# A change to a kernel

A Trainium2 kernel in Tile for eight cores. Each change is traced through the code before it is run; then its result is given, and at the end why.

## The inputs

From the reference program:

~~~python
D_MODEL = 1024
BATCH = 1
SEQ = 2048
DEPTH = 1
D_RNN = D_MODEL
H_R = 16
DH_R = D_RNN // H_R
RG_C = 8.0
CONV_W = 4
D_M = D_MODEL
H_M = 4
DH_M = D_M // H_M
CHUNK = 128
IN_SIZES = [D_RNN, D_RNN, D_M, D_M, D_M, H_M, H_M, D_MODEL, D_MODEL]
D_IN = sum(IN_SIZES)
EPS = 1e-6
kernel_name = "hybrid_rglru_mlstm_gated_block"
_drawn_inputs = setup_float32
def setup_float32(seed: int = 0) -> dict:
    key = jax.random.key(0)
    ks = jax.random.split(key, 24)
    L = DEPTH
    nrm = lambda k, shape, scale: jax.random.normal(k, shape, jnp.float32) * scale
    u = jax.random.uniform(ks[9], (L, D_RNN), jnp.float32, minval=0.9, maxval=0.999)
    s = u ** (1.0 / RG_C)
    rg_lambda = jnp.log(s) - jnp.log1p(-s)
    ml_b_f = jnp.broadcast_to(jnp.linspace(3.0, 6.0, H_M, dtype=jnp.float32), (L, H_M)) + nrm(ks[16], (L, H_M), 0.01)
    return {
        "x": nrm(ks[0], (BATCH, SEQ, D_MODEL), 1.0),
        "g_pre": 1.0 + nrm(ks[1], (L, D_MODEL), 0.05),
        "w_in": nrm(ks[2], (L, D_MODEL, D_IN), D_MODEL ** -0.5),
        "rg_conv_w": nrm(ks[3], (L, CONV_W, D_RNN), CONV_W ** -0.5),
        "rg_conv_b": nrm(ks[4], (L, D_RNN), 0.02),
        "rg_w_a": nrm(ks[5], (L, H_R, DH_R, DH_R), DH_R ** -0.5),
        "rg_b_a": nrm(ks[6], (L, D_RNN), 0.02),
        "rg_w_x": nrm(ks[7], (L, H_R, DH_R, DH_R), DH_R ** -0.5),
        "rg_b_x": nrm(ks[8], (L, D_RNN), 0.02),
        "rg_lambda": rg_lambda,
        "ml_conv_w": nrm(ks[10], (L, CONV_W, D_M), CONV_W ** -0.5),
        "ml_conv_b": nrm(ks[11], (L, D_M), 0.02),
        "ml_w_q": nrm(ks[12], (L, H_M, DH_M, DH_M), DH_M ** -0.5),
        "ml_w_k": nrm(ks[13], (L, H_M, DH_M, DH_M), DH_M ** -0.5),
        "ml_w_v": nrm(ks[14], (L, H_M, DH_M, DH_M), DH_M ** -0.5),
        "ml_b_i": nrm(ks[15], (L, H_M), 0.1),
        "ml_b_f": ml_b_f,
        "ml_norm_g": 1.0 + nrm(ks[17], (L, D_M), 0.05),
        "ml_skip": 1.0 + nrm(ks[18], (L, D_M), 0.05),
        "w_branch_r": nrm(ks[19], (L, D_RNN, D_MODEL), D_RNN ** -0.5),
        "w_branch_m": nrm(ks[20], (L, D_M, D_MODEL), D_M ** -0.5),
        "w_out": nrm(ks[21], (L, D_MODEL, D_MODEL), D_MODEL ** -0.5),
        "g_post": 1.0 + nrm(ks[22], (L, D_MODEL), 0.05),
    }
def setup_float32(seed=0):
    import zlib
    import numpy as np
    out = dict(_drawn_inputs(seed))
    spreads = {}
    factors = {'rg_b_a': 54.384,
     'rg_b_x': 48.522,
     'ml_conv_b': 3.142,
     'ml_b_i': 64.0,
     'ml_skip': 3.763,
     'ml_norm_g': 4.118}
    for name, (base, spread) in spreads.items():
        noise = np.random.default_rng([zlib.crc32(name.encode()), seed]).standard_normal(out[name].shape)
        drawn = base * np.exp(spread * noise) if base else spread * noise
        out[name] = __import__('jax').numpy.asarray(drawn.astype(out[name].dtype))
    for name, factor in factors.items():
        out[name] = (out[name] * factor).astype(out[name].dtype)
    return out
def setup_inputs():
    return {k: jnp.asarray(v).astype(jnp.bfloat16) for k, v in setup_float32(0).items()}
~~~

## The kernel

This version passes the check below.

~~~python
import contextlib
import ml_dtypes
import numpy as np
from concourse import bass, mybir
from concourse.libnrt import PhysicalAddress, get_dma_mask_from_physical, logical_to_physical_core_id
HEADS = ("core_b", "hbm")
def input_shard_spec():
    vec = (None, HEADS)
    return {
        "rg_conv_w": (None, None, HEADS),
        "rg_conv_b": vec,
        "rg_w_a": (None, HEADS, None, None),
        "rg_b_a": vec,
        "rg_w_x": (None, HEADS, None, None),
        "rg_b_x": vec,
        "rg_lambda": vec,
        "ml_conv_w": (None, None, HEADS),
        "ml_conv_b": vec,
        "ml_w_q": (None, HEADS, None, None),
        "ml_w_k": (None, HEADS, None, None),
        "ml_w_v": (None, HEADS, None, None),
        "ml_norm_g": vec,
        "ml_skip": vec,
    }
EPS = 1e-6
G8 = [list(range(8))]
def kernel(tc, ins, outs):
    nc = tc.nc
    bf, f32 = mybir.dt.bfloat16, mybir.dt.float32
    ACT = mybir.ActivationFunctionType
    OP = mybir.AluOpType
    AX = mybir.AxisListType
    out = outs[0]
    pid = nc.sync.partition_id()
    half = pid // 4
    head = pid % 4
    eye = np.eye(128, dtype=np.float32)
    tri = np.triu(np.ones((128, 128), np.float32))
    cons_np = np.concatenate([eye, tri, np.ones((128, 128), np.float32)], axis=1)
    fl = np.zeros((8, 128, 8), np.float32)
    for r in range(8):
        fl[r, :, 0] = r // 4
        fl[r, :, 1 + r % 4] = 1.0
    cons_d = nc.inline_tensor(cons_np, name="cons_tab")
    consb_d = nc.inline_tensor(np.concatenate([eye, tri], axis=1).astype(ml_dtypes.bfloat16), name="consb_tab")
    flag_d = nc.inline_tensor(fl.reshape(8 * 128, 8), name="flag_tab")
    x = ins["x"]
    w_in = ins["w_in"]
    def wseg(off, n):
        return w_in[0, :, bass.ds(off, n)].rearrange("(k p) c -> p k c", p=128)
    with contextlib.ExitStack() as es:
        P = es.enter_context(tc.sbuf_pool(name="per", bufs=1))
        wk = es.enter_context(tc.sbuf_pool(name="wk", bufs=2))
        ps = es.enter_context(tc.psum_pool(name="ps", bufs=4))
        pf = es.enter_context(tc.psum_pool(name="pf", bufs=2))
        pt = es.enter_context(tc.psum_pool(name="pt", bufs=2))
        def T(shape, dt, name, tag=None):
            return P.tile(shape, dt, name=name, tag=tag or name)
        def mmps(name="mm"):
            return ps.tile([128, 512], f32, name=name, tag="mm")
        def flps(name="fl"):
            return pf.tile([128, 512], f32, name=name, tag="fl")
        consb = T([128, 256], bf, "consb")
        nc.scalar.dma_start(out=consb[:], in_=consb_d[:, :])
        idb, trib = consb[:, 0:128], consb[:, 128:256]
        grow = T([8, 128], bf, "grow")
        nc.scalar.dma_start(out=grow[:], in_=ins["g_pre"][0, :].rearrange("(k p) -> k p", p=128))
        w_if8 = T([128, 8, 8], bf, "w_if8")
        nc.scalar.dma_start(out=w_if8[:], in_=w_in[0, :, 5120:5128].rearrange("(k p) c -> p k c", p=128))
        bif8 = T([128, 2, 4], bf, "bif8")
        nc.scalar.dma_start(out=bif8[:, 0, :], in_=ins["ml_b_i"][0, :].partition_broadcast(128))
        nc.scalar.dma_start(out=bif8[:, 1, :], in_=ins["ml_b_f"][0, :].partition_broadcast(128))
        xall = T([128, 8, 1024], bf, "xall", "b16c")
        xh = T([16, 1024], bf, "xh", "kw")
        flag = T([128, 8], f32, "flag")
        w_o = T([128, 8, 258], bf, "w_o", "wB")
        w_mx = T([128, 8, 256], bf, "w_mx", "wA")
        w_rx = T([128, 8, 256], bf, "w_rx", "wC")
        def load_x(i):
            nc.sync.dma_start(out=xall[:, i, :], in_=x[0, bass.ds(half * 1024 + i * 128, 128), :])
        for i in range(3):
            load_x(i)
        nc.sync.dma_start(out=flag[:], in_=flag_d[bass.ds(pid * 128, 128), :])
        nc.sync.dma_start(out=w_o[:, :, 0:256], in_=wseg(4096 + head * 256, 256))
        load_x(3)
        nc.sync.dma_start(out=xh[:], in_=x[0, bass.ds(half * 1008, 16), :])
        nc.sync.dma_start(out=w_rx[:], in_=wseg(head * 256, 256))
        for i in range(4, 8):
            load_x(i)
        prow = T([15, 256], bf, "prow")
        nc.sync.dma_start(out=prow[0:4, :], in_=ins["rg_conv_w"][0, :, :])
        nc.sync.dma_start(out=prow[4:8, :], in_=ins["ml_conv_w"][0, :, :])
        for r, n in enumerate(["rg_conv_b", "rg_b_a", "rg_b_x", "rg_lambda", "ml_conv_b", "ml_norm_g", "ml_skip"]):
            nc.sync.dma_start(out=prow[8 + r:9 + r, :], in_=ins[n][:, :])
        xo = T([128, 2, 1024], bf, "xo")
        for t in range(2):
            nc.sync.dma_start(out=xo[:, t, :], in_=x[0, bass.ds(t * 1024 + pid * 128, 128), :])
        cons = T([128, 384], f32, "cons")
        nc.sync.dma_start(out=cons[:], in_=cons_d[:, :])
        nc.sync.dma_start(out=w_mx[:], in_=wseg(2048 + head * 256, 256))
        w_qkv = {}
        for n in ("ml_w_k", "ml_w_v", "ml_w_q"):
            w_qkv[n] = T([128, 2, 256], bf, n)
            nc.sync.dma_start(out=w_qkv[n][:], in_=ins[n][0, 0, :, :].rearrange("(k p) e -> p k e", p=128))
        w_ga = T([128, 2, 2, 128], bf, "w_ga")
        nc.vector.memset(w_ga[:], 0.0)
        for g, n in enumerate(("rg_w_a", "rg_w_x")):
            for b in range(2):
                nc.sync.dma_start(out=w_ga[b * 64:(b + 1) * 64, g, :, b * 64:(b + 1) * 64], in_=ins[n][0, b::2, :, :].rearrange("m i j -> i m j"))
        w_rz = T([128, 8, 256], bf, "w_rz", "wC")
        nc.sync.dma_start(out=w_rz[:], in_=wseg(1024 + head * 256, 256))
        w_g = []
        for gi in range(2):
            w = T([128, 8, 1024], bf, "w_g%d" % gi, "big%d" % gi)
            for k in range(0, 8, 4):
                nc.sync.dma_start(out=w[:, k:k + 4, :], in_=w_in[0, k * 128:(k + 4) * 128, 5128 + gi * 1024:6152 + gi * 1024].rearrange("(k p) c -> p k c", p=128))
            w_g.append(w)
        w_mz = T([128, 8, 256], bf, "w_mz", "wB")
        nc.sync.dma_start(out=w_mz[:], in_=wseg(3072 + head * 256, 256))
        def load_big(n, tag):
            w = T([128, 8, 1024], bf, n, tag)
            for k in range(0, 8, 4):
                nc.sync.dma_start(out=w[:, k:k + 4, :], in_=ins[n][0, k * 128:(k + 4) * 128, :].rearrange("(k p) c -> p k c", p=128))
            return w
        idf, tri_f, ones_f = cons[:, 0:128], cons[:, 128:256], cons[:, 256:384]
        nbig = T([128, 1], f32, "nbig")
        nc.vector.memset(nbig[:], -1e30)
        mhalf = T([128, 4], f32, "mhalf")
        nc.vector.memset(mhalf[:], -0.5)
        gt = pt.tile([128, 8], bf, name="gt", tag="tr")
        nc.tensor.transpose(out=gt[:], in_=grow[:], identity=idb[0:8, 0:8])
        warm = flps("warm")
        for _ in range(18):
            nc.tensor.matmul(warm[:, 0:256], lhsT=idb, rhs=consb[:], start=True, stop=True)
        gcol = T([128, 8], f32, "gcol")
        nc.vector.tensor_copy(gcol[:], gt[:])
        xT = T([128, 8, 1024], bf, "xT", "b16a")
        xTh = T([128, 8, 3], bf, "xTh")
        xTo = T([128, 8, 256], bf, "xTo")
        junk = T([128, 1024], bf, "junk", "q1")
        def norm_T(src, n, dst, scale_extra=None, cols=slice(0, 128)):
            ss = wk.tile([128, 1], f32, name="ss", tag="ss", bufs=4)
            xs = wk.tile([128, 1024], bf, name="xs", tag="xs", bufs=3)
            nc.scalar.activation(junk[:n, :], src, ACT.Square, scale=1.0 / 32, accum_out=ss[:n, :])
            rs = wk.tile([128, 1], f32, name="rs", tag="rs", bufs=4)
            nc.gpsimd.tensor_scalar(ss[:n, :], ss[:n, :], EPS, None, OP.add)
            nc.gpsimd.tensor_tensor(rs[:n, :], ss[:n, :], mhalf[:n, 0:1], OP.pow)
            if scale_extra is None:
                nc.vector.tensor_scalar(xs[:n, :], src, rs[:n, :], None, OP.mult)
            else:
                nc.vector.tensor_scalar(xs[:n, :], src, rs[:n, :], scale_extra, OP.mult, OP.mult)
            tp = pt.tile([128, 8, 128], bf, name="tp", tag="tr")
            for k in range(8):
                nc.tensor.transpose(out=tp[:, k, 0:n], in_=xs[:n, k * 128:(k + 1) * 128], identity=idb[:n, :n])
            w = cols.stop - cols.start
            nc.vector.tensor_tensor(dst, tp[:, :, cols], gcol[:].unsqueeze(2).to_broadcast([128, 8, w]), OP.mult)
        wsel = wk.tile([128, 8, 2, 4], f32, name="wsel", tag="wsel", bufs=1)
        bif = T([128, 2], f32, "bif")
        to = T([128, 8, 256], bf, "to")
        pre = T([128, 2, 8], f32, "pre")
        def ogate(i):
            p = mmps()
            for k in range(8):
                nc.tensor.matmul(p[:, 0:258], lhsT=xT[:, k, i * 128:(i + 1) * 128], rhs=w_o[:, k, :], start=(k == 0), stop=(k == 7))
            nc.scalar.activation(to[:, i, :], p[:, 0:256], ACT.Tanh, scale=0.5)
            nc.vector.tensor_copy(pre[:, :, i], p[:, 256:258])
        par = T([128, 32], f32, "par")
        parv = par[:].rearrange("p (m r) -> p m r", m=2)
        def pv(mt, r):
            return par[:, mt * 16 + r:mt * 16 + r + 1]
        def diags(row, name, scale):
            dg = T([128, 2, 4, 128], bf, name, name)
            for mt in range(2):
                for wi in range(4):
                    scale(dg[:, mt, wi, :], idb, pv(mt, row + wi))
            return dg
        def proj(w, nh, mt, get=flps):
            p = get()
            for k in range(8):
                nc.tensor.matmul(p[:], lhsT=w[:, k, mt * 128:(mt + 1) * 128], rhs=xT[:, k, nh * 512:(nh + 1) * 512], start=(k == 0), stop=(k == 7))
            return p
        def proj_halo(w, dst, o=0):
            for mt in range(2):
                p = flps()
                for k in range(8):
                    nc.tensor.matmul(p[:, 0:3], lhsT=w[:, k, mt * 128:(mt + 1) * 128], rhs=xTh[:, k, :], start=(k == 0), stop=(k == 7))
                nc.vector.tensor_copy(dst[:, mt, o:o + 3], p[:, 0:3])
        def conv_in(w, d, nh, cp, o=0):
            for mt in range(2):
                p = proj(w, nh, mt)
                cp(d[:, mt, o + 3 + nh * 512:o + 3 + (nh + 1) * 512], p[:])
        rx = T([128, 2, 1028], bf, "rx", "rx")
        mx = T([128, 2, 1028], bf, "mx", "mx")
        def log_sig(dst, src, n):
            t_ = wk.tile([128, 10], f32, name="lab", tag="lab")
            nc.scalar.activation(t_[:, 0:n], src, ACT.Abs)
            nc.scalar.activation(t_[:, 0:n], t_[:, 0:n], ACT.Exp, scale=-1.0)
            nc.scalar.activation(t_[:, 0:n], t_[:, 0:n], ACT.Ln, bias=1.0)
            nc.vector.tensor_scalar(dst, src, 0.0, None, OP.min)
            nc.vector.tensor_tensor(dst, dst, t_[:, 0:n], OP.subtract)
        rg2 = T([128, 4, 2, 1024], bf, "rg2", "b16b")
        u, iu, hs = rg2[:, 0], rg2[:, 1], rg2[:, 2]
        y_r = rg2[:, 3].rearrange("p m (s j) -> p (m s j)", j=128).rearrange("p (s m j) -> p s m j", s=8, m=2)
        rg1 = T([128, 4, 2, 1024], bf, "rg1", "b16c")
        aa = rg1[:, 0:2].rearrange("p a m j -> p (a m j)").bitcast(f32).rearrange("p (m j) -> p m j", m=2)
        b2, sz_r = rg1[:, 2], rg1[:, 3]
        tmp2 = rg1[:, 3].rearrange("p m (b j) -> p (m b) j", b=2)
        def conv_r(mt, nh):
            sl = slice(nh * 512, (nh + 1) * 512)
            acc = aa[:, mt, sl]
            t1, t3 = tmp2[:, 2 * mt, :], tmp2[:, 2 * mt + 1, :]
            tap = lambda wi: rx[:, mt, nh * 512 + wi + 1:nh * 512 + wi + 513]
            nc.gpsimd.tensor_tensor(t1, tap(1), pv(mt, 1).to_broadcast([128, 512]), OP.mult)
            nc.scalar.mul(t3, tap(3), pv(mt, 3))
            nc.vector.tensor_scalar(acc, tap(0), pv(mt, 0), pv(mt, 8), OP.mult, OP.add)
            nc.vector.scalar_tensor_tensor(acc, tap(2), pv(mt, 2), acc, OP.mult, OP.add)
            nc.gpsimd.tensor_tensor(t1, t1, t3, OP.add)
            nc.vector.tensor_tensor(u[:, mt, sl], acc, t1, OP.add)
        hba = T([128, 2, 2], f32, "hba")
        s4 = T([128, 3, 2], f32, "s4")
        def rg_gate(mt, nh):
            sl = slice(nh * 512, (nh + 1) * 512)
            pa = mmps()
            nc.tensor.matmul(pa[:], lhsT=w_ga[:, 0, mt, :], rhs=u[:, mt, sl], start=True, stop=True)
            px = mmps()
            nc.tensor.matmul(px[:], lhsT=w_ga[:, 1, mt, :], rhs=u[:, mt, sl], start=True, stop=True)
            tr = wk.tile([128, 512], f32, name="tr", tag="trr")
            tc.keep_in_program_order(nc.scalar.activation(tr[:], pa[:], ACT.Tanh, bias=hba[:, mt, 0:1], scale=0.5))
            tc.keep_in_program_order(nc.scalar.activation(px[:], px[:], ACT.Tanh, bias=hba[:, mt, 1:2], scale=0.5))
            tc.keep_in_program_order(nc.scalar.activation(pa[:], tr[:], ACT.Tanh, bias=s4[:, 2, mt:mt + 1], scale=s4[:, 2, mt:mt + 1]))
            tc.keep_in_program_order(nc.scalar.activation(aa[:, mt, sl], tr[:], ACT.Exp, bias=s4[:, 0, mt:mt + 1], scale=s4[:, 0, mt:mt + 1]))
            a2 = wk.tile([128, 512], bf, name="a2", tag="a2")
            nc.gpsimd.tensor_tensor(a2[:], aa[:, mt, sl], aa[:, mt, sl], OP.mult)
            nc.vector.scalar_tensor_tensor(iu[:, mt, sl], px[:], 1.0, u[:, mt, sl], OP.add, OP.mult)
            nc.vector.scalar_tensor_tensor(b2[:, mt, sl], a2[:], 1.0, pa[:], OP.add, OP.mult)
        with tc.manual_schedule(engines={mybir.EngineType.Pool}):
          for i in range(10):
              if i < 8:
                  norm_T(xall[:, i, :], 128, xT[:, :, i * 128:(i + 1) * 128])
              else:
                  norm_T(xo[:, i - 8, :], 128, xTo[:, :, (i - 8) * 128:(i - 7) * 128])
              if i == 1:
                  nc.vector.tensor_tensor(wsel[:].rearrange("p k t h -> p (k t) h"), w_if8[:].rearrange("p k (t h) -> p (k t) h", t=2), flag[:, 1:5].unsqueeze(1).to_broadcast([128, 16, 4]), OP.mult)
                  with nc.allow_low_precision(reason="one-hot selection"):
                      nc.vector.tensor_reduce(w_o[:, :, 256:258], wsel[:], AX.X, OP.add)
              if i >= 2:
                  ogate(i - 2)
              if i == 3:
                  norm_T(xh[:], 16, xTh[:], scale_extra=flag[0:16, 0:1], cols=slice(13, 16))
              if i == 4:
                  conv_in(w_rx, rx, 0, nc.scalar.copy, 1)
                  proj_halo(w_rx, rx, 1)
              if i == 5:
                  pp = pt.tile([128, 32], bf, name="pp", tag="tr")
                  for mt in range(2):
                      nc.tensor.transpose(out=pp[:, mt * 16:mt * 16 + 15], in_=prow[:, mt * 128:(mt + 1) * 128], identity=idb[0:15, 0:15])
                  nc.vector.tensor_copy(parv[:, :, 0:15], pp[:].rearrange("p (m r) -> p m r", m=2)[:, :, 0:15])
                  nc.vector.tensor_scalar(hba[:], parv[:, :, 9:11], 0.5, None, OP.mult)
                  dg_m = diags(4, "dg_m", nc.scalar.mul)
          conv_in(w_rx, rx, 1, nc.scalar.copy, 1)
        wt = {}
        for n in ("ml_w_k", "ml_w_q"):
            tp = pt.tile([128, 2, 256], bf, name="wtp", tag="tr")
            for ek in range(2):
                for ik in range(2):
                    nc.tensor.transpose(out=tp[:, ek, ik * 128:(ik + 1) * 128], in_=w_qkv[n][:, ik, ek * 128:(ek + 1) * 128], identity=idb)
            wt[n] = wk.tile([128, 2, 256], bf, name="wt", tag="t512")
            nc.vector.tensor_copy(wt[n][:], tp[:])
        pa_ = flps()
        for ik in range(2):
            for ek in range(2):
                nc.tensor.matmul(pa_[:, ik * 256:(ik + 1) * 256], lhsT=wt["ml_w_q"][:, ek, ik * 128:(ik + 1) * 128], rhs=wt["ml_w_k"][:, ek, :], start=(ek == 0), stop=(ek == 1))
        aqk = T([128, 2, 256], bf, "aqk")
        nc.vector.tensor_scalar(aqk[:].rearrange("p k e -> p (k e)"), pa_[:], 1.0 / 16, None, OP.mult)
        bsel = wk.tile([128, 2, 4], f32, name="bsel", tag="bsel", bufs=1)
        nc.vector.tensor_tensor(bsel[:], bif8[:], flag[:, 1:5].unsqueeze(1).to_broadcast([128, 2, 4]), OP.mult)
        nc.vector.tensor_reduce(bif[:], bsel[:], AX.X, OP.add)
        nc.vector.tensor_scalar(pre[:, 0, :], pre[:, 0, :], bif[:, 0:1], None, OP.add)
        lsrc = T([128, 10], f32, "lsrc")
        nc.vector.tensor_copy(lsrc[:, 8:10], parv[:, :, 11])
        nc.vector.tensor_scalar(lsrc[:, 0:8], pre[:, 1, :], bif[:, 1:2], None, OP.add)
        lf = T([128, 10], f32, "lf")
        log_sig(lf[:], lsrc[:], 10)
        for j, m in enumerate((4.0, 8.0, -4.0)):
            nc.vector.tensor_scalar(s4[:, j, :], lf[:, 8:10], m, None, OP.mult)
        for nh in range(2):
            for mt in range(2):
                conv_r(mt, nh)
        fp = pt.tile([128, 512], f32, name="fp", tag="tr")
        nc.tensor.matmul(fp[:, 0:8], lhsT=tri_f, rhs=lf[:, 0:8], start=True, stop=True)
        nc.tensor.matmul(fp[:, 8:16], lhsT=ones_f, rhs=lf[:, 0:8], start=True, stop=True)
        fs = T([128, 16], f32, "fs")
        nc.vector.tensor_copy(fs[:], fp[:, 0:16])
        cum = T([128, 8], f32, "cum")
        nc.vector.tensor_tensor_scan(cum[:], fs[:, 8:16], nbig[:].to_broadcast([128, 8]), 0.0, OP.add, OP.max)
        F = T([128, 8], f32, "F")
        nc.vector.tensor_tensor(F[:], cum[:], fs[:, 8:16], OP.subtract)
        nc.vector.tensor_tensor(F[:], F[:], fs[:, 0:8], OP.add)
        g = T([128, 8], f32, "g")
        nc.vector.tensor_tensor(g[:], pre[:, 0, :], F[:], OP.subtract)
        L = T([128, 1024], f32, "L")
        for nh in range(2):
            gb = pt.tile([128, 512], f32, name="gb", tag="tr")
            for c in range(4):
                nc.tensor.matmul(gb[:, c * 128:(c + 1) * 128], lhsT=g[:, nh * 4 + c:nh * 4 + c + 1].to_broadcast([128, 128]), rhs=idf, start=True, stop=True)
            nc.vector.tensor_tensor_scan(L[:, nh * 512:(nh + 1) * 512], gb[:], nbig[:].to_broadcast([128, 512]), -1e30 if nh == 0 else L[:, 511:512], OP.max, OP.max)
        Lend = T([128, 8], f32, "Lend")
        nc.vector.tensor_copy(Lend[:], L[:].rearrange("p (c j) -> p c j", j=128)[:, :, 127])
        sc = T([128, 2], f32, "sc")
        nc.vector.tensor_tensor(sc[:, 0:1], cum[:, 7:8], L[:, 1023:1024], OP.add)
        nc.vector.tensor_scalar(sc[:, 1:2], L[:, 1023:1024], 0.0, cum[:, 7:8], OP.max, OP.add)
        scr = T([128, 8, 2], f32, "scr")
        with tc.collective(replica_groups=G8, shared_outs=[scr[:]], sems=1) as cc:
            n = cc.remote_dma_broadcast_einops(scr[:], sc[:], remote_sem=cc.sems[0], repeat="R p f -> S p R f")
            cc.wait_inc(cc.sems[0], n, acquire=[scr[:]])
        wg = T([128, 8], f32, "wg")
        nc.vector.tensor_tensor(wg[:], g[:], Lend[:], OP.subtract)
        dec = T([128, 8], f32, "dec")
        nc.vector.tensor_tensor(dec[:, 1:8], Lend[:, 0:7], Lend[:, 1:8], OP.subtract)
        for nh in range(2):
            conv_in(w_mx, mx, nh, nc.vector.tensor_copy)
        proj_halo(w_mx, mx)
        for nh in range(2):
            for mt in range(2):
                rg_gate(mt, nh)
        tc.keep_in_program_order(nc.scalar.activation(wg[:], wg[:], ACT.Exp))
        tc.keep_in_program_order(nc.scalar.activation(dec[:, 1:8], dec[:, 1:8], ACT.Exp))
        c2 = T([128, 2, 1024], bf, "c2", "c2")
        for nh in range(2):
            for mt in range(2):
                p = mmps()
                for wi in range(4):
                    nc.tensor.matmul(p[:], lhsT=dg_m[:, mt, wi, :], rhs=mx[:, mt, nh * 512 + wi:nh * 512 + wi + 512], start=(wi == 0), stop=(wi == 3))
                tc.keep_in_program_order(nc.scalar.activation(c2[:, mt, nh * 512:(nh + 1) * 512], p[:], ACT.Silu, bias=pv(mt, 12)))
        headv = nc.vector.partition_id() % 4
        kw = T([128, 8, 256], bf, "kw", "kw")
        va = T([128, 8, 257], bf, "va")
        nc.vector.memset(va[:, :, 256:257], 1.0)
        Cst = T([128, 8, 2, 257], bf, "Cst")
        def kv(c):
            ct = pt.tile([128, 256], bf, name="ct", tag="tr")
            for k in range(2):
                nc.tensor.transpose(out=ct[:, k * 128:(k + 1) * 128], in_=c2[:, k, c * 128:(c + 1) * 128], identity=idb)
            pk = mmps()
            for k in range(2):
                nc.tensor.matmul(pk[:, 0:256], lhsT=mx[:, k, 3 + c * 128:3 + (c + 1) * 128], rhs=w_qkv["ml_w_v"][:, k, :], start=(k == 0), stop=(k == 1))
            nc.scalar.mul(kw[:, c, :], ct[:], wg[:, c:c + 1])
            nc.scalar.copy(va[:, c, 0:256], pk[:, 0:256])
        def state(c):
            for d in range(2):
                st = mmps("st")
                nc.tensor.matmul(st[:, 0:257], lhsT=kw[:, c, d * 128:(d + 1) * 128], rhs=va[:, c, :], start=True, stop=True)
                if c == 0:
                    nc.vector.tensor_copy(Cst[:, 0, d, :], st[:, 0:257])
                else:
                    nc.vector.scalar_tensor_tensor(Cst[:, c, d, :], Cst[:, c - 1, d, :], dec[:, c:c + 1], st[:, 0:257], OP.mult, OP.add)
        def decay_tables():
            sin = T([128, 2], f32, "sin")
            nc.vector.tensor_scalar(sin[:], scr[:, bass.ds(headv, 1), :].rearrange("p a b -> p (a b)"), flag[:, 0:1], None, OP.mult)
            nc.vector.tensor_scalar(L[:], L[:], sin[:, 1:2], None, OP.max)
            M = L
            enm = T([128, 8], f32, "enm")
            for c in range(8):
                nc.sync.dma_start(out=enm[:, c:c + 1], in_=M[0:1, c * 128:(c + 1) * 128])
            W = T([128, 8, 128], bf, "W", "dg_m")
            EE = rg2[:, 0]
            E1, E2 = EE[:, 0], EE[:, 1]
            nc.vector.memset(E1[:, 0:128], 0.0)
            D1 = rg2[:, 3].rearrange("p m j -> p (m j)").bitcast(f32).rearrange("p (c j) -> p c j", j=128)
            D2 = rg1[:, 3].rearrange("p m j -> p (m j)").bitcast(f32).rearrange("p (c j) -> p c j", j=128)
            Mv = M[:].rearrange("p (c j) -> p c j", j=128)
            nc.gpsimd.tensor_tensor(D1, Mv, g[:].unsqueeze(2).to_broadcast([128, 8, 128]), OP.subtract)
            nc.gpsimd.tensor_tensor(D2[:, 1:8, :], Mv[:, 1:8, :], Lend[:, 0:7].unsqueeze(2).to_broadcast([128, 7, 128]), OP.subtract)
            tc.keep_in_program_order(nc.scalar.activation(W[:], D1, ACT.Exp, scale=-1.0))
            tc.keep_in_program_order(nc.scalar.activation(E1[:, 128:1024].rearrange("p (c j) -> p c j", j=128), D2[:, 1:8, :], ACT.Exp, scale=-1.0))
            tc.keep_in_program_order(nc.scalar.activation(E2, M[:], ACT.Exp, bias=sin[:, 0:1], scale=-1.0))
            nc.vector.tensor_tensor(enm[:], enm[:], F[:], OP.add)
            tc.keep_in_program_order(nc.scalar.activation(enm[:], enm[:], ACT.Exp, scale=-1.0))
            nc.vector.tensor_tensor(W[:], W[:], trib.unsqueeze(1).to_broadcast([128, 8, 128]), OP.min)
            return enm, W, E1, E2
        tg = T([128, 2, 2, 1024], bf, "tg")
        def gate(t, gi, e):
            p = flps()
            for k in range(8):
                nc.tensor.matmul(p[:], lhsT=xTo[:, k, t * 128:(t + 1) * 128], rhs=w_g[gi][:, k, e * 512:(e + 1) * 512], start=(k == 0), stop=(k == 7))
            tc.keep_in_program_order(nc.scalar.activation(tg[:, t, gi, e * 512:(e + 1) * 512], p[:], ACT.Tanh, scale=0.5))
        def gates(t, gi):
            for e in range(2):
                gate(t, gi, e)
        kv(0)
        kv(1)
        for c in range(8):
            state(c)
            if c + 2 < 8:
                kv(c + 2)
            if c == 2:
                gates(0, 0)
        Crv = T([128, 8, 514], bf, "Crv", "Crv")
        with tc.collective(replica_groups=G8, shared_outs=[Crv[:]], sems=1) as cc:
            n = cc.remote_dma_broadcast_einops(Crv[:], Cst[:, 7, :, :].rearrange("p d e -> p (d e)"), remote_sem=cc.sems[0], repeat="R p f -> S p R f")
            cc.wait_inc(cc.sems[0], n, acquire=[Crv[:]])
        qT = T([128, 2, 1024], bf, "qT")
        q1 = T([128, 2, 1024], bf, "q1")
        q2 = T([128, 2, 1024], bf, "q2")
        def qk(nh):
            sl = slice(nh * 512, (nh + 1) * 512)
            for mt in range(2):
                p = mmps()
                for k in range(2):
                    nc.tensor.matmul(p[:], lhsT=aqk[:, k, mt * 128:(mt + 1) * 128], rhs=c2[:, k, sl], start=(k == 0), stop=(k == 1))
                nc.vector.tensor_copy(qT[:, mt, sl], p[:])
        def q12(nh):
            sl = slice(nh * 512, (nh + 1) * 512)
            for mt in range(2):
                nc.vector.tensor_tensor(q1[:, mt, sl], qT[:, mt, sl], E1[:, sl], OP.mult)
                nc.vector.tensor_tensor(q2[:, mt, sl], qT[:, mt, sl], E2[:, sl], OP.mult)
        enm, W, E1, E2 = decay_tables()
        gates(0, 1)
        tc.keep_in_program_order(nc.scalar.activation(b2[:], b2[:], ACT.Sqrt, scale=0.25))
        with tc.manual_schedule(engines={mybir.EngineType.DVE, mybir.EngineType.PE}):
            qk(0)
            qk(1)
            q12(0)
            q12(1)
            for mt in range(2):
                tc.keep_in_program_order(nc.vector.tensor_tensor(iu[:, mt, :], b2[:, mt, :], iu[:, mt, :], OP.mult))
            bb = iu
            hend = T([128, 2], f32, "hend")
            for mt in range(2):
                nc.vector.tensor_tensor_scan(hs[:, mt, :], aa[:, mt, :], bb[:, mt, :], 0.0, OP.mult, OP.add)
                nc.vector.tensor_copy(hend[:, mt:mt + 1], hs[:, mt, 1023:1024])
            hrv = T([128, 8, 2], f32, "hrv")
            with tc.collective(replica_groups=G8, shared_outs=[hrv[:]], sems=1) as cc:
                n = cc.remote_dma_broadcast_einops(hrv[:], hend[:], remote_sem=cc.sems[0], repeat="R p f -> S p R f")
                cc.wait_inc(cc.sems[0], n, acquire=[hrv[:]])
            def zgate(w, s):
                for nh in range(2):
                    for mt in range(2):
                        p = proj(w, nh, mt)
                        tc.keep_in_program_order(nc.scalar.activation(s[:, mt, nh * 512:(nh + 1) * 512], p[:], ACT.Silu))
            zgate(w_rz, sz_r)
            skc = T([128, 2, 1024], bf, "skc", "rx")
            for mt in range(2):
                nc.vector.tensor_scalar(skc[:, mt, :], c2[:, mt, :], pv(mt, 14), None, OP.mult)
            hin = T([128, 2], f32, "hin")
            nc.vector.tensor_scalar(hin[:], hrv[:, bass.ds(headv, 1), :].rearrange("p a b -> p (a b)"), flag[:, 0:1], None, OP.mult)
            for mt in range(2):
                nc.vector.tensor_tensor_scan(hs[:, mt, :], aa[:, mt, :], bb[:, mt, :], hin[:, mt:mt + 1], OP.mult, OP.add)
                nc.vector.tensor_tensor(y_r[:, :, mt, :], hs[:, mt, :].rearrange("p (s j) -> p s j", j=128), sz_r[:, mt, :].rearrange("p (s j) -> p s j", j=128), OP.mult)
            ya_r = T([128, 8, 2, 128], bf, "ya_r")
            with tc.collective(replica_groups=G8, shared_outs=[ya_r[:]], sems=1) as cc:
                n = cc.remote_dma_broadcast_einops(ya_r[:].rearrange("p s m j -> p s (m j)"), y_r.rearrange("p s m j -> p s (m j)"), remote_sem=cc.sems[0], rearrange="R p S f -> S p R f")
                cc.wait_inc(cc.sems[0], n, acquire=[ya_r[:]])
            sz_m = T([128, 2, 1024], bf, "sz_m", "mx")
            zgate(w_mz, sz_m)
            w_br_r = load_big("w_branch_r", "b16a")
            w_br_m = load_big("w_branch_m", "b16c")
            w_out = load_big("w_out", "b16b")
            Cin = T([128, 2, 257], bf, "Cin")
            nc.vector.tensor_scalar(Cin[:].rearrange("p d e -> p (d e)"), Crv[:, bass.ds(headv, 1), :].rearrange("p a b -> p (a b)"), flag[:, 0:1], None, OP.mult)
            PT = T([128, 8, 128], bf, "PT", "dg_r")
            z = to
            mv = T([128, 8, 2], f32, "mv")
            den = T([128, 8], f32, "rd")
            rstd = T([128, 8], f32, "rstd")
            y_m = T([128, 8, 2, 128], bf, "y_m", "c2")
            for hf in range(2):
                p = mmps()
                for cc_ in range(4):
                    c = hf * 4 + cc_
                    cs = slice(c * 128, (c + 1) * 128)
                    for k in range(2):
                        nc.tensor.matmul(p[:, cc_ * 128:(cc_ + 1) * 128], lhsT=c2[:, k, cs], rhs=qT[:, k, cs], start=(k == 0), stop=(k == 1))
                nc.vector.tensor_tensor(PT[:, hf * 4:(hf + 1) * 4, :].rearrange("p c j -> p (c j)"), W[:, hf * 4:(hf + 1) * 4, :].rearrange("p c j -> p (c j)"), p[:], OP.mult)
            def chunk_mm(c):
                cs = slice(c * 128, (c + 1) * 128)
                p = mmps()
                nc.tensor.matmul(p[:, 0:257], lhsT=PT[:, c, :], rhs=va[:, c, :], start=True, stop=False)
                if c:
                    for d in range(2):
                        nc.tensor.matmul(p[:, 0:257], lhsT=q1[:, d, cs], rhs=Cst[:, c - 1, d, :], start=False, stop=False)
                for d in range(2):
                    nc.tensor.matmul(p[:, 0:257], lhsT=q2[:, d, cs], rhs=Cin[:, d, :], start=False, stop=(d == 1))
                return p
            def chunk_ew(c, p):
                nc.vector.scalar_tensor_tensor(z[:, c, :], to[:, c, :], 1.0, p[:, 0:256], OP.add, OP.mult)
                dm = wk.tile([128, 1], f32, name="dm", tag="dm")
                nc.vector.tensor_scalar(dm[:], p[:, 256:257], enm[:, c:c + 1], None, OP.max)
                bs = wk.tile([128, 6], f32, name="bs", tag="bs")
                nc.vector.bn_stats(bs[:], z[:, c, :])
                nc.vector.scalar_tensor_tensor(den[:, c:c + 1], p[:, 256:257], -1.0, dm[:], OP.mult, OP.max)
                nc.vector.bn_aggr(mv[:, c, :], bs[:])
                if c % 2:
                    h2 = slice(c - 1, c + 1)
                    nc.vector.tensor_tensor(rstd[:, h2], den[:, h2], den[:, h2], OP.mult)
                    nc.vector.scalar_tensor_tensor(rstd[:, h2], rstd[:, h2], 4.0 * EPS, mv[:, h2, 1], OP.mult, OP.add)
                    nc.gpsimd.tensor_tensor(rstd[:, h2], rstd[:, h2], mhalf[:, 0:2], OP.pow)
            def hnorm(hf):
                tps = [pt.tile([128, 512], bf, name="htp%d" % m, tag="tr") for m in range(2)]
                for cc_ in range(4):
                    c = hf * 4 + cc_
                    hn = wk.tile([128, 256], bf, name="hn", tag="hn", bufs=4)
                    nc.vector.tensor_scalar(hn[:], z[:, c, :], mv[:, c, 0:1], rstd[:, c:c + 1], OP.subtract, OP.mult)
                    for mt in range(2):
                        nc.tensor.transpose(out=tps[mt][:, cc_ * 128:(cc_ + 1) * 128], in_=hn[:, mt * 128:(mt + 1) * 128], identity=idb)
                return tps
            def yout(hf, tps):
                hsl = slice(hf * 4, hf * 4 + 4)
                sl = slice(hf * 512, (hf + 1) * 512)
                yms = []
                for mt in range(2):
                    ym1 = wk.tile([128, 512], bf, name="ym1", tag="t512")
                    nc.vector.scalar_tensor_tensor(ym1[:], tps[mt][:], pv(mt, 13), skc[:, mt, sl], OP.mult, OP.add)
                    yms.append(ym1)
                for mt in range(2):
                    nc.vector.tensor_tensor(y_m[:, hsl, mt, :], yms[mt][:].rearrange("p (s j) -> p s j", j=128), sz_m[:, mt, sl].rearrange("p (s j) -> p s j", j=128), OP.mult)
            cp = {}
            def run(mms, ews):
                for c in mms:
                    cp[c] = chunk_mm(c)
                for c in ews:
                    chunk_ew(c, cp.pop(c))
            run((0, 1, 2, 3), (0, 1))
            gate(1, 0, 0)
            run((4, 5), (2, 3))
            run((6, 7), (4, 5))
            gate(1, 0, 1)
            tp0 = hnorm(0)
            run((), (6, 7))
            gate(1, 1, 0)
            yout(0, tp0)
            gate(1, 1, 1)
            yout(1, hnorm(1))
        ya_m = T([128, 8, 2, 128], bf, "ya_m")
        with tc.collective(replica_groups=G8, shared_outs=[ya_m[:]], sems=1) as cc:
            n = cc.remote_dma_broadcast_einops(ya_m[:].rearrange("p s m j -> p s (m j)"), y_m[:].rearrange("p s m j -> p s (m j)"), remote_sem=cc.sems[0], rearrange="R p S f -> S p R f")
            cc.wait_inc(cc.sems[0], n, acquire=[ya_m[:]])
        gpost = T([128, 1024], bf, "gpost", "dg_r")
        nc.sync.dma_start(out=gpost[:], in_=ins["g_post"][0, :].partition_broadcast(128))
        yy = T([128, 2, 1024], bf, "yy", "wC")
        yT = T([128, 8, 256], bf, "yT", "L")
        fin = T([128, 2, 1024], bf, "fin", "wA")
        frv = [T([128, 7, 1024], bf, "frv%d" % t, "big%d" % t) for t in range(2)]
        def branch(gi, w, ya, t, e, get):
            p = get()
            for kk in range(8):
                nc.tensor.matmul(p[:], lhsT=ya[:, 4 * t + kk // 2, kk % 2, :], rhs=w[:, kk, e * 512:(e + 1) * 512], start=(kk == 0), stop=(kk == 7))
            return p
        def brr(t, e):
            es_ = slice(e * 512, (e + 1) * 512)
            p = branch(0, w_br_r, ya_r, t, e, flps)
            nc.vector.scalar_tensor_tensor(yy[:, t, es_], tg[:, t, 0, es_], 1.0, p[:], OP.add, OP.mult)
        for t, e in ((0, 0), (0, 1), (1, 0)):
            brr(t, e)
        cuts = [[slice(0, 512), slice(512, 1024)], [slice(c, c + 256) for c in range(0, 1024, 256)]]
        with tc.collective(replica_groups=G8, shared_outs=[f[:] for f in frv], sems=7) as cc:
            pin = tc.keep_in_program_order
            def brm(t, e):
                es_ = slice(e * 512, (e + 1) * 512)
                p = branch(1, w_br_m, ya_m, t, e, mmps)
                yg = wk.tile([128, 512], bf, name="yg", tag="t512")
                pin(nc.vector.scalar_tensor_tensor(yg[:], tg[:, t, 1, es_], 1.0, p[:], OP.add, OP.mult))
                pin(nc.vector.tensor_tensor(yy[:, t, es_], yy[:, t, es_], yg[:], OP.add))
                tp = pt.tile([128, 4, 128], bf, name="ytp", tag="tr")
                for j in range(4):
                    nc.tensor.transpose(out=tp[:, j, :], in_=yy[:, t, e * 512 + j * 128:e * 512 + (j + 1) * 128], identity=idb)
                nc.scalar.copy(yT[:, e * 4:(e + 1) * 4, t * 128:(t + 1) * 128], tp[:])
            def outp(t):
                pq = [mmps(), mmps()]
                s2 = wk.tile([128, 2], f32, name="s2", tag="s2")
                pg = []
                for dh in range(2):
                    for e in range(2):
                        for d in range(dh * 4, dh * 4 + 4):
                            nc.tensor.matmul(pq[e][:], lhsT=yT[:, d, t * 128:(t + 1) * 128], rhs=w_out[:, d, e * 512:(e + 1) * 512], start=(d == 0), stop=(d == 7))
                        if dh:
                            jk = wk.tile([128, 512], bf, name="jk", tag="thc")
                            nc.scalar.activation(jk[:], pq[e][:], ACT.Square, scale=1.0 / 32, accum_out=s2[:, e:e + 1])
                            if e:
                                nc.scalar.activation(r2[:], s2[:, 1:2], ACT.Sqrt, bias=s0[:])
                                nc.vector.reciprocal(r2[:], r2[:])
                            else:
                                r2 = wk.tile([128, 1], f32, name="r2", tag="r2")
                                s0 = wk.tile([128, 1], f32, name="s0", tag="s0")
                                nc.vector.tensor_scalar(s0[:], s2[:, 0:1], 4.0 * EPS, None, OP.add)
                            on = wk.tile([128, 512], bf, name="on", tag="a2")
                            nc.vector.tensor_tensor(on[:], pq[e][:], gpost[:, e * 512:(e + 1) * 512], OP.mult)
                            pg.append(on)
                return pg, r2
            def post(t, pg, r2, cs):
                for cut in cs:
                    e, w = cut.start // 512, cut.stop - cut.start
                    tc.keep_in_program_order(nc.vector.scalar_tensor_tensor(fin[:, t, cut], pg[e][:, cut.start % 512:cut.start % 512 + w], r2[:], xo[:, t, cut], OP.mult, OP.add))
            def send(t, nsem):
                for j, cut in enumerate(cuts[t]):
                    w = cut.stop - cut.start
                    fr = frv[t][:].rearrange("p r c -> p (r c)")[:, 7 * cut.start:7 * cut.stop].rearrange("p (r c) -> p r c", r=7)
                    sem = cc.sems[nsem]
                    nsem += 1
                    for arm in tc.SwitchCoreId([mybir.EngineType.Pool], n=512):
                        lg = arm.logical
                        rank = lg % 8
                        node = arm.node_id_4
                        p0 = logical_to_physical_core_id(lg - rank, node, trn_type="TRN2")
                        pa0 = PhysicalAddress.from_phys(p0, node_id=node)
                        mask = get_dma_mask_from_physical(int(arm) % 128, p0)
                        if rank:
                            cc.remote_dma(fr[:, rank - 1, :], fin[:, t, cut], remote_sem=sem, pid=pa0.pnc, routing_id=pa0.rid, dma_engine_mask=mask, local_sem=cc.sems[6])
                            if nsem == 6:
                                cc.wait_inc(cc.sems[6], 6 * bin(mask).count("1"), acquire_for_writing=[fin[:]], block_collective=True)
                        else:
                            if nsem == 1:
                                cc.wait_entry_barrier(synchronizes=[f[:] for f in frv])
                            cc.wait_inc(sem, 80, acquire=[fr])
                    with tc.If(pid == 0):
                        if j == 0:
                            nc.sync.dma_start(out=out[0, t * 1024:t * 1024 + 128, :], in_=fin[:, t, :])
                        nc.sync.dma_start(out=out[0, t * 1024 + 128:(t + 1) * 1024, cut].rearrange("(r p) f -> p r f", p=128), in_=fr)
            brm(0, 0)
            brm(0, 1)
            brr(1, 1)
            o0 = outp(0)
            post(0, *o0, cuts[0][:1])
            brm(1, 0)
            post(0, *o0, cuts[0][1:])
            brm(1, 1)
            send(0, 0)
            post(1, *outp(1), cuts[1])
            send(1, 2)
~~~

## The check

Each version is built for the chip and then run in the instruction-level simulator with its race detector on. The run must end, and the outputs must be finite and agree with the reference within bounds. A version can fail by a data race, a semaphore race, a deadlock, NaN or inf, wrong values, a read of memory that it has not written, or a refusal by the build. The simulator fills memory that was never written with NaN and refuses most reads of bytes that still belong to an earlier tile. Tile gives a tile its slot at its first write; tiles of one tag take their slots in the order in which the code first writes them, while other ready work may be reordered; a deadlock over slots is found when the kernel is built.

## Change 1, to the kernel above

~~~diff
--- before.py
+++ after.py
@@ -520,11 +520,11 @@
                     cp[c] = chunk_mm(c)
                 for c in ews:
                     chunk_ew(c, cp.pop(c))
+            gate(1, 0, 0)
             run((0, 1, 2, 3), (0, 1))
-            gate(1, 0, 0)
+            gate(1, 0, 1)
             run((4, 5), (2, 3))
             run((6, 7), (4, 5))
-            gate(1, 0, 1)
             tp0 = hnorm(0)
             run((), (6, 7))
             gate(1, 1, 0)
@@ -550,47 +550,43 @@
             es_ = slice(e * 512, (e + 1) * 512)
             p = branch(0, w_br_r, ya_r, t, e, flps)
             nc.vector.scalar_tensor_tensor(yy[:, t, es_], tg[:, t, 0, es_], 1.0, p[:], OP.add, OP.mult)
-        for t, e in ((0, 0), (0, 1), (1, 0)):
+        for t, e in ((0, 0), (0, 1), (1, 0), (1, 1)):
             brr(t, e)
         cuts = [[slice(0, 512), slice(512, 1024)], [slice(c, c + 256) for c in range(0, 1024, 256)]]
         with tc.collective(replica_groups=G8, shared_outs=[f[:] for f in frv], sems=7) as cc:
             pin = tc.keep_in_program_order
-            def brm(t, e):
+            def brm_mm(t, e, p, ks):
+                for kk in ks:
+                    nc.tensor.matmul(p[:], lhsT=ya_m[:, 4 * t + kk // 2, kk % 2, :], rhs=w_br_m[:, kk, e * 512:(e + 1) * 512], start=(kk == 0), stop=(kk == 7))
+            def brm_ew(t, e, p):
                 es_ = slice(e * 512, (e + 1) * 512)
-                p = branch(1, w_br_m, ya_m, t, e, mmps)
                 yg = wk.tile([128, 512], bf, name="yg", tag="t512")
-                pin(nc.vector.scalar_tensor_tensor(yg[:], tg[:, t, 1, es_], 1.0, p[:], OP.add, OP.mult))
-                pin(nc.vector.tensor_tensor(yy[:, t, es_], yy[:, t, es_], yg[:], OP.add))
+                nc.vector.scalar_tensor_tensor(yg[:], tg[:, t, 1, es_], 1.0, p[:], OP.add, OP.mult)
+                nc.vector.tensor_tensor(yy[:, t, es_], yy[:, t, es_], yg[:], OP.add)
+            def brm_tr(t, e):
                 tp = pt.tile([128, 4, 128], bf, name="ytp", tag="tr")
                 for j in range(4):
                     nc.tensor.transpose(out=tp[:, j, :], in_=yy[:, t, e * 512 + j * 128:e * 512 + (j + 1) * 128], identity=idb)
-                nc.scalar.copy(yT[:, e * 4:(e + 1) * 4, t * 128:(t + 1) * 128], tp[:])
-            def outp(t):
-                pq = [mmps(), mmps()]
-                s2 = wk.tile([128, 2], f32, name="s2", tag="s2")
-                pg = []
-                for dh in range(2):
-                    for e in range(2):
-                        for d in range(dh * 4, dh * 4 + 4):
-                            nc.tensor.matmul(pq[e][:], lhsT=yT[:, d, t * 128:(t + 1) * 128], rhs=w_out[:, d, e * 512:(e + 1) * 512], start=(d == 0), stop=(d == 7))
-                        if dh:
-                            jk = wk.tile([128, 512], bf, name="jk", tag="thc")
-                            nc.scalar.activation(jk[:], pq[e][:], ACT.Square, scale=1.0 / 32, accum_out=s2[:, e:e + 1])
-                            if e:
-                                nc.scalar.activation(r2[:], s2[:, 1:2], ACT.Sqrt, bias=s0[:])
-                                nc.vector.reciprocal(r2[:], r2[:])
-                            else:
-                                r2 = wk.tile([128, 1], f32, name="r2", tag="r2")
-                                s0 = wk.tile([128, 1], f32, name="s0", tag="s0")
-                                nc.vector.tensor_scalar(s0[:], s2[:, 0:1], 4.0 * EPS, None, OP.add)
-                            on = wk.tile([128, 512], bf, name="on", tag="a2")
-                            nc.vector.tensor_tensor(on[:], pq[e][:], gpost[:, e * 512:(e + 1) * 512], OP.mult)
-                            pg.append(on)
-                return pg, r2
+                pin(nc.scalar.copy(yT[:, e * 4:(e + 1) * 4, t * 128:(t + 1) * 128], tp[:]))
+            def outp_mm(t, pq, dh, es_=(0, 1)):
+                for e in es_:
+                    for d in range(dh * 4, dh * 4 + 4):
+                        nc.tensor.matmul(pq[e][:], lhsT=yT[:, d, t * 128:(t + 1) * 128], rhs=w_out[:, d, e * 512:(e + 1) * 512], start=(d == 0), stop=(d == 7))
+            def sq(p, n, acc):
+                jk = wk.tile([128, 512], bf, name="jk", tag="thc")
+                pin(nc.scalar.activation(jk[:, 0:n], p, ACT.Square, scale=1.0 / 32, accum_out=acc))
+            def gp(p, e):
+                on = wk.tile([128, 512], bf, name="on", tag="a2")
+                nc.vector.tensor_tensor(on[:], p, gpost[:, e * 512:(e + 1) * 512], OP.mult)
+                return on
+            def rsq(s2):
+                r2 = wk.tile([128, 1], f32, name="r2", tag="r2")
+                pin(nc.scalar.activation(r2[:], s2[:, 2:3], ACT.Sqrt, bias=s2[:, 3:4]))
+                return r2
             def post(t, pg, r2, cs):
                 for cut in cs:
                     e, w = cut.start // 512, cut.stop - cut.start
-                    tc.keep_in_program_order(nc.vector.scalar_tensor_tensor(fin[:, t, cut], pg[e][:, cut.start % 512:cut.start % 512 + w], r2[:], xo[:, t, cut], OP.mult, OP.add))
+                    pin(nc.vector.scalar_tensor_tensor(fin[:, t, cut], pg[e][:, cut.start % 512:cut.start % 512 + w], r2[:], xo[:, t, cut], OP.mult, OP.add))
             def send(t, nsem):
                 for j, cut in enumerate(cuts[t]):
                     w = cut.stop - cut.start
@@ -614,16 +610,58 @@
                             cc.wait_inc(sem, 80, acquire=[fr])
                     with tc.If(pid == 0):
                         if j == 0:
-                            nc.sync.dma_start(out=out[0, t * 1024:t * 1024 + 128, :], in_=fin[:, t, :])
-                        nc.sync.dma_start(out=out[0, t * 1024 + 128:(t + 1) * 1024, cut].rearrange("(r p) f -> p r f", p=128), in_=fr)
-            brm(0, 0)
-            brm(0, 1)
-            brr(1, 1)
-            o0 = outp(0)
-            post(0, *o0, cuts[0][:1])
-            brm(1, 0)
-            post(0, *o0, cuts[0][1:])
-            brm(1, 1)
-            send(0, 0)
-            post(1, *outp(1), cuts[1])
+                            pin(nc.sync.dma_start(out=out[0, t * 1024:t * 1024 + 128, :], in_=fin[:, t, :]))
+                        pin(nc.sync.dma_start(out=out[0, t * 1024 + 128:(t + 1) * 1024, cut].rearrange("(r p) f -> p r f", p=128), in_=fr))
+            with tc.manual_schedule(engines={mybir.EngineType.DVE, mybir.EngineType.PE}):
+                p = mmps()
+                brm_mm(0, 0, p, range(8))
+                brm_ew(0, 0, p)
+                p = mmps()
+                brm_mm(0, 1, p, range(6))
+                brm_tr(0, 0)
+                brm_mm(0, 1, p, range(6, 8))
+                brm_ew(0, 1, p)
+                p = mmps()
+                brm_mm(1, 0, p, range(6))
+                brm_tr(0, 1)
+                brm_mm(1, 0, p, range(6, 8))
+                brm_ew(1, 0, p)
+                pq = [mmps(), mmps()]
+                s2 = wk.tile([128, 4], f32, name="s2", tag="s2")
+                outp_mm(0, pq, 0)
+                brm_tr(1, 0)
+                outp_mm(0, pq, 1)
+                sq(pq[0][:], 512, s2[:, 0:1])
+                sq(pq[1][:], 512, s2[:, 2:3])
+                nc.vector.tensor_scalar(s2[:, 3:4], s2[:, 0:1], 4.0 * EPS, None, OP.add)
+                pg = [gp(pq[e][:], e) for e in range(2)]
+                r2 = rsq(s2)
+                p = mmps()
+                brm_mm(1, 1, p, range(8))
+                nc.vector.reciprocal(r2[:], r2[:])
+                post(0, pg, r2, cuts[0][:1])
+                brm_ew(1, 1, p)
+                post(0, pg, r2, cuts[0][1:])
+                pa, pb, pc = mmps(), mmps(), flps()
+                s2 = wk.tile([128, 4], f32, name="s2", tag="s2")
+                cols = ((pa, 0, 512), (pb, 512, 256), (pc, 768, 256))
+                def part(p, c0, n, ds):
+                    for d in ds:
+                        nc.tensor.matmul(p[:, 0:n], lhsT=yT[:, d, 128:256], rhs=w_out[:, d, c0:c0 + n], start=(d == 0), stop=(d == 7))
+                for q in cols:
+                    part(*q, range(4))
+                brm_tr(1, 1)
+                for j, q in enumerate(cols):
+                    part(*q, range(4, 8))
+                    sq(q[0][:, 0:q[2]], q[2], s2[:, j:j + 1])
+                pg = [gp(pa[:], 0)]
+                nc.vector.scalar_tensor_tensor(s2[:, 3:4], s2[:, 0:1], 4.0 * EPS, s2[:, 1:2], OP.add, OP.add)
+                r2 = rsq(s2)
+                on = wk.tile([128, 512], bf, name="on", tag="a2")
+                for p, c0 in ((pb, 0), (pc, 256)):
+                    nc.vector.tensor_tensor(on[:, c0:c0 + 256], p[:, 0:256], gpost[:, 512 + c0:768 + c0], OP.mult)
+                pg.append(on)
+                nc.vector.reciprocal(r2[:], r2[:])
+                send(0, 0)
+                post(1, pg, r2, cuts[1])
             send(1, 2)
~~~

### Trace

1. The diff, in order.
 - `gate(1, 0, 0)` and `gate(1, 0, 1)` each move earlier in the first manual block: tag "fl", `tg[:, 1, 0]`, ACT Tanh.
 - `brr(1, 1)` moves ahead of the collective: "fl", `yy[:, 1, 512:1024]`.
 - `brm` splits into `brm_mm`, `brm_ew`, `brm_tr`: tags "mm", "t512", "tr". The yT copy is now pinned and the DVE pins go.
 - `outp` splits into `outp_mm`, `sq`, `gp`, `rsq`: `s2` becomes [128,4], `s0` vanishes; tags "thc", "a2", "r2".
 - The output DMAs gain pins.
 - The tail becomes a manual schedule on DVE and PE. The t=1 output uses three banks `pa`, `pb`, `pc`, and `send(0, 0)` moves after the t=1 matmuls.

2. Gate moves: can PE stall forever? PE order is now gate(1,0,0), chunks 0-3, gate(1,0,1), chunks 4,5, chunks 6,7. "fl" has 2 slots, and the last earlier user of each is a `zgate` or `gate` product released by a pinned ACT read that precedes the new one in program order. Those ACT reads need only PE work already issued. Chunks 0-3 fill the four "mm" slots once the two PT products are read by DVE. Chunk 4 needs chunk 0's slot, released by `chunk_ew(0, ...)`, which in DVE order comes in the first `run`. Chunk 6 needs `chunk_ew(2, ...)`, issued in the second `run`. No cycle arises. `xTo` and `w_g[0]` were written long before, and `tg[:, 1, 0, :]` has no earlier reader.

3. `brr(1, 1)` earlier: it reads `tg[:, 1, 0, 512:1024]` from gate(1,0,1), `ya_r` and `w_br_r`, all produced above it. It writes the `yy` quarter that `brm_ew(1, 1, p)` later reads. The four brr products rotate through two "fl" slots, each freed by its DVE instruction.

4. "mm" slots in the tail, in first-write order: p00→0, p01→1, p10→2, pq[0]→3, pq[1]→0, p11→1, pa→2, pb→3.
 - pq[1] needs p00 freed: `brm_ew(0, 0, p)` is first on DVE.
 - p11 needs p01 freed by `brm_ew(0, 1, p)`, and pa needs p10 freed by `brm_ew(1, 0, p)`. Both precede the t=0 statistics on DVE.
 - pb needs pq[0] freed, by `sq(pq[0][:], 512, s2[:, 0:1])` and `gp`. Both depend only on `outp_mm(0, pq, 1)`, earlier on PE.
 - pc takes an "fl" slot freed by the brr instruction on DVE.
 None waits on a later PE instruction.

5. Does DVE and PE order cross? DVE: ew00, ew01, ew10, s2 add, gp, gp, reciprocal, post cut 0, ew11, post cut 1, gp(pa), s2 sum, two products, reciprocal, post(1). The first reciprocal waits on `rsq`, which waits on the squares of pq and the DVE add before it. ew11 waits on `brm_mm(1, 1, p, range(8))`, ahead of the pa work. PE then reaches `brm_tr(1, 1)`, needing ew11, whose predecessors need nothing later from PE. gp(pa) needs the `range(4, 8)` matmuls, after brm_tr(1,1) and its ACT copy. Pinned ACT order is copy00, copy01, copy10, sq, sq, sqrt, copy11, three sq, sqrt, and agrees with this. The chain is acyclic.

6. "tr" has 2 slots: ytp00, ytp01, ytp10, ytp11. The first two follow hnorm(1)'s pair, read by `yout(1, hnorm(1))`. ytp10 waits on copy00 and ytp11 on copy01. Both copies depend on earlier transposes only.

7. Are yT bytes written before being read? `outp_mm(0, pq, 0)` reads d 0-3, columns 0:128, from copy00. dh=1 reads d 4-7 from copy01. `part(*q, range(4))` reads columns 128:256, d 0-3, from copy10, and `range(4, 8)` follows brm_tr(1,1), giving copy11. Every slice has its writer ahead in program order, so Tile sees the dependency.

8. Do interleaved accumulations disturb one another? brm_mm(0,1) runs kk 0-5, then four transposes, then kk 6-7. The Trainium skill's page on PSUM says a `first_mm` matmul clears written-bits over its own bank and written quadrants only. The transposes land in a "tr" bank, and pa, pb, pc each own a bank. d=0 starts each and d=7 ends it, so all sums are complete.

9. PSUM sharing by engines: `sq` on ACT and `gp` on DVE both read pq[0], pa, pb and pc. The skill's PSUM page says even two reads on one bank collide. Tile serialises same-bank access by two engines within one tile, so the ACT square and the DVE product are ordered.

10. Statistics. t=0: s2[0] holds half 0, s2[2] half 1, s2[3] = s2[0] + 4·EPS, and `rsq` takes sqrt(s2[2] + s2[3]), the old formula. t=1: s2[0], s2[1], s2[2] cover 512, 256, 256 columns, s2[3] = s2[0] + 4·EPS + s2[1], and the root adds s2[2]. No column is read unwritten: in t=0 column 1 is neither written nor read. The bias operand is a [128,1] fp32 SBUF column, a legal pointer scalar.

11. "a2" slots: the first two `on` tiles are pg[0], pg[1] of t=0. gp(pa) reuses the first, read last by post cut 0; the fourth reuses the second, read by post cut 1. Both posts precede on DVE. The last `on` takes pb at 0:256 with gpost 512:768 and pc at 256:512 with gpost 768:1024. `cuts[1]` entries 512 and 768 then read pg[1] at 0 and 256, which matches. "t512", "thc", "s2" and "r2" tiles are all released by earlier instructions. s2 grows 8 bytes and s0 is gone.

12. `send(0, 0)` now sits inside the manual block, with the Pool switch and `tc.If(pid == 0)`. It reads fin[:, 0], written by both posts of t=0 earlier. Semaphores 0 and 1 are used with waits of 80 as before; `nsem == 1` still does the entry barrier, and `nsem == 6` still falls on the last piece. All cores keep the same sequence, so the increments are unchanged. post(1) writes fin[:, 1], disjoint from those reads. The If body holds SP DMAs only, while the manual engines are DVE and PE. How the builder treats control flow in a manual block is not printed; the first manual block holds collectives but no visible If. No refusal follows from the lines.

13. Does frv still overwrite live weights? Its slots "big0" and "big1" belong to w_g, whose last readers, the gates, end in the first manual block. The collective still lists both frv tiles in `shared_outs` and keeps its entry barrier, so arrivals remain held back.

14. Weighing: no fault was found. The riskiest new access is pb in the slot of pq[0], which could have closed a PE–DVE cycle; `pg = [gp(pq[e][:], e) for e in range(2)]` precedes anything waiting on pb and closes it. What remains is the unseen handling of the If inside the manual block. The forecast is a pass.

Verdict before the run: it passes the check (chance of passing: 85 in 100).

### Result

The version passed the check.

## Why change 1 passed

A near version read memory that it had not written, or went out of bounds:

~~~text
concourse.bass_interp.WorkerFailure: Worker process crashed during simulation: 1 (exit code 1), 2 (exit code 1), 3 (exit code 1), 4 (exit code 1), 5 (exit code 1), 6 (exit code 1), 7 (exit code 1), 8 (exit code 1)
Worker 1 raised RuntimeError: Attempt to read data for sbuf tensor yy_1382 (id: 161) accessed memory that's potentially conflicting with
- w_rz_166 (line 58, id: 23)
(The other workers' errors are in this exception's `raised`, and on stderr.)
~~~

From that version to this one:

~~~diff
--- before.py
+++ after.py
@@ -551,5 +551,5 @@
             p = branch(0, w_br_r, ya_r, t, e, flps)
             nc.vector.scalar_tensor_tensor(yy[:, t, es_], tg[:, t, 0, es_], 1.0, p[:], OP.add, OP.mult)
-        for t, e in ((0, 0), (0, 1), (1, 0)):
+        for t, e in ((0, 0), (0, 1), (1, 0), (1, 1)):
             brr(t, e)
         cuts = [[slice(0, 512), slice(512, 1024)], [slice(c, c + 256) for c in range(0, 1024, 256)]]
@@ -643,18 +643,23 @@
                 brm_ew(1, 1, p)
                 post(0, pg, r2, cuts[0][1:])
-                pq = [mmps(), mmps()]
+                pa, pb, pc = mmps(), mmps(), flps()
                 s2 = wk.tile([128, 4], f32, name="s2", tag="s2")
-                outp_mm(1, pq, 0)
+                cols = ((pa, 0, 512), (pb, 512, 256), (pc, 768, 256))
+                def part(p, c0, n, ds):
+                    for d in ds:
+                        nc.tensor.matmul(p[:, 0:n], lhsT=yT[:, d, 128:256], rhs=w_out[:, d, c0:c0 + n], start=(d == 0), stop=(d == 7))
+                for q in cols:
+                    part(*q, range(4))
                 brm_tr(1, 1)
-                outp_mm(1, pq, 1, (0,))
-                sq(pq[0][:], 512, s2[:, 0:1])
-                for c0 in (0, 256):
-                    for d in range(4, 8):
-                        nc.tensor.matmul(pq[1][:, c0:c0 + 256], lhsT=yT[:, d, 128:256], rhs=w_out[:, d, 512 + c0:768 + c0], start=False, stop=(d == 7))
-                    sq(pq[1][:, c0:c0 + 256], 256, s2[:, 1 + c0 // 256:2 + c0 // 256])
-                pg = [gp(pq[0][:], 0)]
+                for j, q in enumerate(cols):
+                    part(*q, range(4, 8))
+                    sq(q[0][:, 0:q[2]], q[2], s2[:, j:j + 1])
+                pg = [gp(pa[:], 0)]
                 nc.vector.scalar_tensor_tensor(s2[:, 3:4], s2[:, 0:1], 4.0 * EPS, s2[:, 1:2], OP.add, OP.add)
                 r2 = rsq(s2)
-                pg.append(gp(pq[1][:], 1))
+                on = wk.tile([128, 512], bf, name="on", tag="a2")
+                for p, c0 in ((pb, 0), (pc, 256)):
+                    nc.vector.tensor_tensor(on[:, c0:c0 + 256], p[:, 0:256], gpost[:, 512 + c0:768 + c0], OP.mult)
+                pg.append(on)
                 nc.vector.reciprocal(r2[:], r2[:])
                 send(0, 0)
~~~

The easiest place to break was the fourth quarter of `yy`. `yy` carries tag "wC" with one buffer, so its slot last held `w_rz`, whose bytes stay there until overwritten. `brm_ew` does `nc.vector.tensor_tensor(yy[:, t, es_], yy[:, t, es_], yg[:], OP.add)`, a read before its own write, so each of the four quarters needs a `brr` first.

The old tail called `brr(1, 1)` by itself; the rewritten tail has no such call. The line `for t, e in ((0, 0), (0, 1), (1, 0), (1, 1)):` supplies it, so `yy[:, 1, 512:1024]` is written before `brm_ew(1, 1, p)` reads it.

The near version kept the loop at three pairs. Its message names a read of `yy_1382` that conflicts with `w_rz_166`, the earlier tile of that slot; only the fourth quarter lacked a writer, and the first instruction to read it is the add in `brm_ew(1, 1, p)`. The rule, from the message and the stated check, is that the simulator refuses most reads of bytes still belonging to an earlier tile.

The other differing lines, the split into `pa`, `pb`, `pc`, give each column range its own start and stop and its own bank.

On a chip. No chip run of this version is shown, and a pass in the simulator leaves that open.

The trace in hindsight. The forecast was right. Step 3 decided it: it saw that `brr(1, 1)` writes the `yy` quarter that `brm_ew(1, 1, p)` later reads, though it did not mention the "wC" slot or `w_rz`. Step 9 is false in part: `gp` is called on pq[0], pq[1] and pa only, while pb and pc are read by the separate `nc.vector.tensor_tensor` in the loop `for p, c0 in ((pb, 0), (pc, 256)):`. That instruction is on DVE too, so the ordering against `sq` that the step concludes still holds. Steps 1, 12 and 13 call the DVE and PE block the first manual block, but the code has a Pool one before it, which holds no collective; nothing in the forecast turns on that. The doubt in steps 12 and 14 about the If inside the manual block is settled by the pass.

To carry over. When a read-modify-write helper is split or rescheduled and a standalone initialising call is dropped, check that every slice it reads has a writer first, especially where the tile reuses another tile's slot.
